# A change to a kernel

A Trainium2 kernel in raw Bass. Each change is traced through the code before it is run; then its result is given, and at the end why.

## The inputs

From the reference program:

~~~python
D_MODEL = 1024
BATCH = 1
SEQ = 512
DEPTH = 2
GRID_W = 64
CTX_LEN = 256
GROUP_W = D_MODEL // 4
D_MIX = 4 * GROUP_W
NA_HEADS = 4
NA_HD = GROUP_W // NA_HEADS
NA_KH = 8
NA_KW = 16
MLA_HEADS = 4
MLA_NOPE = 64
MLA_ROPE = 32
MLA_V = GROUP_W // MLA_HEADS
MLA_Q_RANK = 256
MLA_KV_RANK = 128
DIFF_HEADS = 4
DIFF_V = GROUP_W // DIFF_HEADS
DIFF_QK = DIFF_V // 2
SSD_D_INNER = GROUP_W
SSD_HD = 64
SSD_HEADS = SSD_D_INNER // SSD_HD
SSD_GROUPS = 2
SSD_STATE = 128
SSD_CONV = 5
SSD_CHUNK = 64
SSD_XBC = SSD_D_INNER + 2 * SSD_GROUPS * SSD_STATE
NA_IN = 3 * NA_HEADS * NA_HD
MLA_IN = MLA_Q_RANK + MLA_KV_RANK + MLA_ROPE
DIFF_IN = 2 * DIFF_HEADS * 2 * DIFF_QK + DIFF_HEADS * DIFF_V
SSD_IN = SSD_D_INNER + SSD_XBC + 2 * SSD_HEADS
N_IN = NA_IN + MLA_IN + DIFF_IN + SSD_IN
SPLIT_AT = [NA_IN, NA_IN + MLA_IN, NA_IN + MLA_IN + DIFF_IN]
ROPE_DIM = 32
ROPE_BASE = 10000.0
Q_BLOCK = 128
MOE_GROUPS = 4
MOE_EPG = 4
MOE_EXPERTS = MOE_GROUPS * MOE_EPG
MOE_TOP_K = 2
~~~

The reference program's inputs, by name, type and shape:

~~~text
x: float32 [1, 512, 1024]
c: float32 [1, 1024]
ctx: float32 [1, 256, 1024]
c_ctx: float32 [1024]
w_mod: float32 [2, 1024, 6144]
b_mod: float32 [2, 6144]
g_mix: float32 [2, 1024]
w_in: float32 [2, 1024, 2984]
w_out: float32 [2, 1024, 1024]
na_g_q: float32 [2, 64]
na_g_k: float32 [2, 64]
na_rel_bias: float32 [2, 4, 15, 31]
mla_g_qa: float32 [2, 256]
mla_w_qb: float32 [2, 256, 384]
mla_g_kva: float32 [2, 128]
mla_w_kvb: float32 [2, 128, 512]
mla_g_q: float32 [2, 96]
mla_g_k: float32 [2, 96]
diff_g_q: float32 [2, 32]
diff_g_k: float32 [2, 32]
diff_lambda: float32 [2, 4, 32]
diff_g_sub: float32 [2, 64]
ssd_conv_w: float32 [2, 5, 768]
ssd_conv_b: float32 [2, 768]
ssd_dt_bias: float32 [2, 2, 4]
ssd_a_log: float32 [2, 2, 4]
ssd_d: float32 [2, 2, 4]
ssd_g_norm: float32 [2, 256]
g_ffn: float32 [2, 1024]
moe_w_group: float32 [2, 1024, 4]
moe_b_group: float32 [2, 4]
moe_w_expert: float32 [2, 1024, 16]
moe_b_expert: float32 [2, 16]
moe_w_gate: float32 [2, 16, 1024, 512]
moe_w_up: float32 [2, 16, 1024, 512]
moe_w_down: float32 [2, 16, 512, 1024]
~~~

## The kernel

This version passes the check below. Parts that the changes do not touch are left out, as marked.

~~~python
from contextlib import ExitStack
import math
import numpy as np
import concourse.bass as bass
from concourse import mybir
ALU = mybir.AluOpType
ACT = mybir.ActivationFunctionType
AX = mybir.AxisListType
F32 = mybir.dt.float32
I32 = mybir.dt.int32
P = 128
D = 1024
DC = D // P
LAYERS = 2
# ... lines 15 to 39 left out
EXP, EPG, GROUPS, FF = 16, 4, 4, 512
# ... lines 41 to 89 left out
M_X = 0
M_GU = [A_B + DC * N, A_B + DC * N + 2 * DC * FF, A_F - 1048]
M_D = [M_GU[1] + 2 * DC * FF, M_GU[1] + 2 * DC * FF + FC * D]
M_Y = M_D[1] + FC * D
assert M_Y + 2 * D <= M_GU[2] and M_GU[2] + 2 * DC * FF <= ARENA
# ... lines 95 to 118 left out
    for L in range(LAYERS):
# ... lines 120 to 137 left out
def bc(ap, *free):
    return bass.AP(ap.tensor, ap.offset, [list(ap.ap[0])] + [list(x) for x in free])
# ... lines 140 to 146 left out
def build(nc, io, out):
    st = ExitStack()
    with st:
        sems = {}
        def S(name):
            if name not in sems:
                sems[name] = st.enter_context(nc.semaphore(name))
            return sems[name]
# ... lines 155 to 178 left out
        for nm, shape, dt in (("f_rows", (N + 1, D), F32),
                              ("y_rows", (NBMAX * P, D), F32), ("v_rows", (SEQ, GW), F32)):
            dram[nm] = nc.dram_tensor(nm, shape, dt).ap()
        hT = hT_[:, :].rearrange("p (c n) -> p c n", c=DC)
        def ar(off, n):
            return X[:, off:off + n]
# ... lines 185 to 225 left out
        MODN = 6 * D // 512
# ... lines 227 to 288 left out
        for L in range(LAYERS):
# ... lines 290 to 364 left out
        for L in range(LAYERS):
# ... lines 366 to 368 left out
        for L, dd, t in SU:
            YU.append(YU[-1] + (1 if t in out_tiles(L) else 0))
        ITEMS = [rank_items(L)[0] for L in range(LAYERS)]
        NI = [len(it) for it in ITEMS]
        I0 = [0, NI[0]]
        SUBS = [[(k, q) for k, it in enumerate(ITEMS[L]) for q in range(it[2])] for L in range(LAYERS)]
        NS = [len(x) for x in SUBS]
        G0 = [0, NS[0]]
        def subs_through(L, r):
            return G0[L] + sum(1 for k, _ in SUBS[L] if ITEMS[L][k][0] <= r)
        def first_sub(L, k):
            return SUBS[L].index((k, 0))
# ... lines 381 to 383 left out
        TAIL_ACT = [2 * TAIL_G[0], TAIL_G[1]]
        TAIL_E, TAIL_I = [EXP - 1, 12], [NI[0], 12]
        def ring_e(L, pos):
            return pos + 1 if pos >= TAIL_E[L] else pos
        def ring_i(L, k):
            return k + 1 if k >= TAIL_I[L] else k
        def item_par(L, k):
            return ring_i(L, k) % 2
        def parity_items(L, k):
            return sum(1 for l2 in range(L + 1) for j in range(NI[l2]) if item_par(l2, j) == item_par(L, k) and (l2 < L or j < k))
        def stores(L, par, k):
            return 4 * sum(1 for l2 in range(L + 1) for j in range(NI[l2]) if item_par(l2, j) == par and (l2 < L or j < k))
        def slot_loads(n, L, pos):
            return sum(1 for l2 in range(L + 1) for j in range(EXP - 1)
                       if ring_e(l2, j) % n == ring_e(L, pos) % n and (l2 < L or j <= pos))
        def slot_before(n, L, pos):
            r = ring_e(L, pos) - n
            return None if r == TAIL_E[L] else r - 1 if r > TAIL_E[L] else r
        def tail_at(per, L, lo, i, n):
            return per[L] * i + per[0] * lo + n if L else per[0] * i + n
        def tail_mark(L, what, n):
            order = [("gu", 0), ("gu", 1), ("ht", 0)]
            order += [("gu", 2), ("ht", 1), ("dn", 0), ("ht", 2), ("dn", 1), ("dn", 2)] if TAIL_G[L] == 3 else [("dn", 0), ("ht", 1), ("dn", 1)]
            return 2 * (L + 1) + 2 + order.index((what, n))
        def next_item(L, g):
# ... lines 409 to 414 stand in the diff
        silu_c = [ar(A_F + 8704, 32 * DC), ar(A_D + 4096, 32 * DC), ssd[:, 0:32 * DC]]
        def modrow(i):
            return ar(modrow_at[mod_part(i)][i % 2], 512)
        def mod_w(i):
            return ar(MOD_AT[i], 4096)
        rs = ar(A_F + 3264, N)
        wqb = ar(A_D, 768)
        wkvb = ar(A_D + XW, 512)
        sca = A_F + F_KM
        scs = A_F + F_KM + 3328
        nds = A_F + 8 * N
        def cT(t):
            return ar(scs + 384 * (t % 2), 384).rearrange("p (c n) -> p c n", c=3)
        def sq_m(t):
            return ar(scs + 768 + 768 * (t % 2), 768)
        def ncol(L, kind, n=P):
            return cols[0:n, COL_N + 4 * L + kind:COL_N + 4 * L + kind + 1]
        def att_cols(kind, u, k=0, n=4):
            a = 16 * kind + 4 * (u % 4) + (2 * k if ALLU[u][2] < CT else k)
            return att[:, a:a + n]
        def ratio_cols(u, n):
            return att[:, 48 + 2 * (u % 4):48 + 2 * (u % 4) + n]
        sq_dif = ar(A_D + 2048, NT * GW).rearrange("p (t d) -> p t d", t=NT)
        sq_scan = p[:, :, PSQ:PSQ + GW]
        near4 = ar(A_D, HEADS * 2 * NEAR).rearrange("p (h q n) -> p h q n", h=HEADS, q=2)
        wo_at = [A_E + c * D for c in range(3)] + [A_E + 4096 + c * D for c in range(3)] + [A_D, A_D + D]
# ... lines 441 to 451 left out
            return ar(sca + 1536 + 256 * (w % 2), 256)
        def xdte(w):
            return ar(sca + 2048 + 256 * (w % 2), 256)
        def state(dd):
            return ar(sca + 2560 + 256 * dd, 256)
        ytmp = ar(sca + 3072, 256)
        yacc = ar(A_RAW, NT * GW).rearrange("p (t d) -> p t d", t=NT)
        ftok = ar(A_F, 2 * D).rearrange("p (b n) -> p b n", b=2)
        wr = ar(A_F + 2 * D + N, DC * 32).rearrange("p (k n) -> p k n", k=DC)
        RT = A_F + 4 * D
        def r_(off, n):
            return ar(RT + off, n)
        r_lg = r_(0, 120).rearrange("p (t n) -> p t n", t=NT)
        r_oh = [r_(420, 96).rearrange("p (t e) -> p t e", t=NT), r_(516, 96).rearrange("p (t e) -> p t e", t=NT)]
        r_pre = r_(852, (NT + 1) * EXP).rearrange("p (t e) -> p t e", t=NT + 1)
        lgT = ar(A_F + 2 * D, N)
        oh_row = ar(A_F + 6 * D, TOPK * NT * P).rearrange("p (k t n) -> p k t n", k=TOPK, t=NT)
        oh_blk = ar(A_F + 6 * D + TOPK * NT * P, TOPK * NT * NBMAX).rearrange("p (k t n) -> p k t n", k=TOPK, t=NT)
        r_sel = r_(612, 96).rearrange("p (t e) -> p t e", t=NT)
        def r6(k):
            return r_(168 + 6 * k, 6)
        def xg(par):
            return ar(M_X + par * D, D)
        def xT(par):
            return ar(M_X + 2 * D + par * D, D)
# ... lines 477 to 485 stand in the diff
            return ar(M_GU[r % 3], 2 * DC * FF).rearrange("p (k n) -> p k n", k=DC)
        def gate_w(r):
            return gu_w(r)[:, :, 0:FF]
        def up_w(r):
            return gu_w(r)[:, :, FF:2 * FF]
        def down_w(r):
            return ar(M_D[r % 2], FC * D).rearrange("p (k n) -> p k n", k=FC)
        def gate_up_cols(r, c, q):
            return bc(ar(M_GU[r % 3] + 2 * c * FF + q * P, 1), (FF, 2), (1, P))
        def y_item(k):
            return dram["y_rows"][k * P:(k + 1) * P, :]
        def r12(i, k):
            return ar(M_GU[0] + (2 * (i % 4) + k) * D, D)
        def sq_tile(i):
            return ar(M_GU[1] + (i % 2) * D, D).rearrange("p (c n) -> p c n", c=DC)
        def w_diag(k, t):
            n = k * NT + t
            return rows[:, n * P:(n + 1) * P] if n < DC else ar(A_F + 7144 + (n - DC) * P, P)
        restok = ar(A_F, 4 * D).rearrange("p (b n) -> p b n", b=4)
        def residual(t):
            return hT[:, :, t * P:(t + 1) * P]
        gate_sub = ar(M_X + 4 * D + 14 * P, 2 * P)
        def y_pair(i, k):
            return ar(M_GU[1] + (2 * i + k) * D, D)
        def win_loads(L, j):
# ... lines 511 to 524 left out
        def _(sp):
            sp.dma_start(K[:, :], io["consts"]).then_inc(S("tables_in"), 16)
            sp.dma_start(cols[:, :], io["cols"]).then_inc(S("tables_in"), 16)
            for t in range(NT):
                src = io["ctx"][0, t * P:(t + 1) * P, :] if t < CT else io["x"][0, (t - CT) * P:(t - CT + 1) * P, :]
                sp.dma_start(ar(A_B + t * D, D), src).then_inc(S(f"x_in{t // 2}"), 16)
# ... lines 531 to 560 left out
            for L in range(LAYERS):
                if L:
                    sp.wait_ge(S("gu_ps"), subs_through(0, EXP - 3))
# ... lines 564 to 568 left out
                    sp.wait_ge(S("dn_ps"), G0[1])
# ... lines 570 to 608 left out
                for c0, c1 in ((0, 3), (3, 6), (6, 8)):
                    sp.dma_start(ar(wo_at[c0], (c1 - c0) * D).rearrange("p (k n) -> p k n", k=c1 - c0), wov[:, c0:c1, :]
# ... lines 611 to 627 left out
                def load_gate_up(pos):
                    e, r = expert_at(pos), ring_e(L, pos)
                    if pos >= 3:
                        q = slot_before(3, L, pos)
                        if q is None:
                            sp.wait_ge(S("xt_ps"), I0[L] + TAIL_I[L] + 1)
                        else:
                            sp.wait_ge(S("gu_ps"), subs_through(L, q))
                    sp.dma_start(gu_w(r), wgv[bass.ds(e, 1)].rearrange("e p k n -> p (e k) n")).then_inc(S(f"gu_in{r % 3}"), 16)
                def load_down(pos):
                    e, r = expert_at(pos), ring_e(L, pos)
                    if pos >= 2:
                        q = slot_before(2, L, pos)
                        if q is None:
                            sp.wait_ge(S("xt_ps"), I0[L] + TAIL_I[L] + 1)
                        else:
                            sp.wait_ge(S("dn_ps"), subs_through(L, q))
# ... lines 645 to 668 left out
                for pos in range(3, TAIL_E[L]):
                    load_gate_up(pos)
                    load_down(pos - 1)
                load_down(TAIL_E[L] - 1)
                lo, n_tail = tail_range(sp, L)
                with sp.Fori(0, n_tail) as i:
                    e = sp.value_load(blk_e[0:1, bass.ds(i + (RANKED - 1), 1)], min_val=0, max_val=EXP - 1)
                    sp.wait_ge(S("t_pe"), tail_at(TAIL_PE, L, lo, i, 2 * L + 1))
                    sp.dma_start(gu_w(TAIL_E[L]), wgv[bass.ds(e, 1)].rearrange("e p k n -> p (e k) n")).then_inc(S("t_gu"), 16)
                    sp.wait_ge(S("t_pe"), tail_at(TAIL_PE, L, lo, i, 2 * L + 2))
                    sp.dma_start(down_w(TAIL_E[L]), wdv[bass.ds(e, 1)].rearrange("e p k n -> p (e k) n")).then_inc(S("t_wd"), 16)
                for pos in range(TAIL_E[L], EXP - 1):
# ... lines 681 to 688 left out
        def _(pe):
            pe.wait_ge(S("tables_in"), 32)
            for t in range(NT):
# ... lines 692 to 695 left out
                for c in range(DC):
                    last = pe.transpose(PS[:, 2 * (t % 2) + c // 4, (c % 4) * P:(c % 4 + 1) * P],
                                        ar(A_B + t * D + c * P, P), ident)
# ... lines 699 to 1076 left out
                if L == 0:
                    pe.wait_ge(S("ftok_a"), OT0[L] + T)
                    for i in range(MOD_ROUTE, MOD_LATE):
                        mod_job(i)
                if L == LAYERS - 1:
                    pe.wait_ge(S("gates_ready"), 1)
                    for i, t in enumerate(tl[2:], 2):
                        residual_rows(i, t)
                fill_clock(2 if L else 7)
                pe.wait_ge(S("oh_ready"), L + 1)
                jobs_ = [(k, t) for k in range(TOPK) for t in range(T)]
                for n_, (k, t) in enumerate(jobs_):
                    last = pe.matmul(PS[:, 6, 0:NBMAX], oh_row[:, k, t, :], oh_blk[:, k, t, :], start=(n_ == 0),
                                     stop=(n_ == len(jobs_) - 1))
                last.then_inc(S("slot_ps"), 1)
                if L == 0:
                    for i in range(MOD_ROUTE, MOD_LATE):
                        mod_columns(i)
                fill_clock(6)
            def ranks(L):
                t0, T = out_tiles(L)[0], OTN[L]
                pe.wait_ge(S("sel_done"), L + 1)
                pe.matmul(PS[:, 5, t0 * EXP:NT * EXP], triU, r_sel[:, t0:, :], start=True, stop=False, skip_group_check=True)
                pe.matmul(PS[:, 5, t0 * EXP:NT * EXP], ones, r_pre[:, 0:T, :], start=False, stop=True, skip_group_check=True)
                pe.matmul(PS[:, 5, NT * EXP:(NT + 1) * EXP], ones, r_pre[:, T, :], start=True, stop=True).then_inc(S("rank_ps"), 1)
            def experts(L):
# ... lines 1103 to 1109 stand in the diff
                    pe.wait_ge(S(f"xg_in{item_par(L, k)}"), 16 * (parity_items(L, k) + 1))
                    if I0[L] + k > 0:
                        pe.wait_ge(S("xT_a"), I0[L] + k)
                        pe.wait_ge(S("xT_d"), I0[L] + k)
                    for c in range(DC):
                        last = pe.transpose(PS[:, c // 4, (c % 4) * P:(c % 4) * P + n], xg(item_par(L, k))[0:n, c * P:(c + 1) * P],
                                            ident[0:n, 0:n])
                    last.then_inc(S("xt_ps"), 1)
                def gate_up(g):
                    k, sub = SUBS[L][g]
                    r, part, _ = it[k]
                    if sub == 0:
                        pe.wait_ge(S("xT_a"), I0[L] + k + 1)
                        pe.wait_ge(S("xT_d"), I0[L] + k + 1)
                        if part == 0:
# ... lines 1125 to 1131 stand in the diff
                            last = pe.matmul(PS[32 * q:32 * q + 32, 2 + g % 2, 0:2 * P], xT(item_par(L, k))[:, a:a + SUB],
                                             gate_up_cols(ring_e(L, r), c, q), start=(c == 0), stop=(c == DC - 1))
                            if free and c == 0 and q == 0:
                                last.then_inc(S("t_pe"), 1)
                    last.then_inc(S("gu_ps"), 1)
                def h_transpose(g):
                    pe.wait_ge(S("h_done"), g0 + g + 1)
                    if g >= 2:
                        pe.wait_ge(S("hT_ev"), g0 + g - 1)
                    pe.transpose(PS[:, 4 + 3 * (g % 2), 0:P], hid_g(g), ident).then_inc(S("ht_ps"), 1)
                def down(g):
                    k, sub = SUBS[L][g]
                    r, part, _ = it[k]
                    wd = down_w(ring_e(L, r))
                    pe.wait_ge(S("hT_ev"), g0 + g + 1)
                    if sub == 0 and part == 0:
                        pe.wait_ge(S(f"wd_in{ring_e(L, r) % 2}"), 16 * slot_loads(2, L, r))
                    if g >= 2:
                        pe.wait_ge(S("y_a"), g0 + g - 1)
                    for c in range(FC):
# ... lines 1152 to 1180 stand in the diff
                    for c in range(DC):
                        for q in range(4):
                            a = c * P + s * SUB
                            last = pe.matmul(PS[32 * q:32 * q + 32, 2 + s % 2, 0:2 * P], xT(par)[:, a:a + SUB],
                                             gate_up_cols(TAIL_E[L], c, q), start=(c == 0), stop=(c == DC - 1))
                    last.then_inc(S("t_pe"), 1)
                def tail_h(s, i):
                    pe.wait_ge(S("t_dve"), tail_at(TAIL_DVE, L, lo, i, (2 + 2 * s)))
                    pe.transpose(PS[:, 4 + 3 * (s % 2), 0:P], hid_g(s), ident).then_inc(S("t_pe"), 1)
                def tail_down(s, i):
                    pe.wait_ge(S("t_dve"), tail_at(TAIL_DVE, L, lo, i, (3 + 2 * s)))
                    for c in range(FC):
                        for q in range(4):
                            last = pe.matmul(PS[32 * q:32 * q + 32, 5 + s % 2, 0:2 * P], hidT_g(s)[:, c * SUB:(c + 1) * SUB],
                                             wd[:, c, q * 2 * P:(q + 1) * 2 * P], start=(c == 0), stop=(c == FC - 1))
                    last.then_inc(S("t_pe"), 1)
                with pe.Fori(0, n_tail) as i:
                    pe.wait_ge(S("xT_a"), I0[L] + TAIL_I[L])
                    pe.wait_ge(S("xT_d"), I0[L] + TAIL_I[L])
                    pe.wait_ge(S("t_xg"), 16 * (i + lo) + 16)
                    pe.nop(nofuse=True)
                    for c in range(DC):
                        last = pe.transpose(PS[:, c // 4, (c % 4) * P:(c % 4) * P + n], xg(par)[0:n, c * P:(c + 1) * P], ident[0:n, 0:n])
                    last.then_inc(S("t_pe"), 1)
                    pe.wait_ge(S("t_dve"), tail_at(TAIL_DVE, L, lo, i, 1))
                    pe.wait_ge(S("t_gu"), 16 * (i + lo) + 16)
                    tail_gate_up(0)
                    tail_gate_up(1)
                    tail_h(0, i)
                    if G == 3:
                        tail_gate_up(2)
                        tail_h(1, i)
                    pe.wait_ge(S("t_wd"), 16 * (i + lo) + 16)
                    pe.wait_ge(S("y_a"), g0 + gt)
                    tail_down(0, i)
                    tail_h(G - 1, i)
                    tail_down(1, i)
                    if G == 3:
                        pe.wait_ge(S("t_act"), tail_at(TAIL_ACT, L, lo, i, 4))
                        tail_down(2, i)
                    pe.wait_ge(S("t_dve"), tail_at(TAIL_DVE, L, lo, i, TAIL_DVE[L]))
# ... lines 1222 to 1228 stand in the diff
                    if i > MOD_LATE:
                        mod_columns(i - 1)
                mod_columns(2 * MODN - 1)
                def tile_sums(t):
                    pe.wait_ge(S("sq_done"), sq_base(1, 0) + t + 1)
                    for c in range(DC):
                        last = pe.matmul(PS[:, 1 + 2 * (t % 2), (t // 2) * P:(t // 2 + 1) * P], ones, sq_tile(t)[:, c, :], start=(c == 0),
                                         stop=(c == DC - 1), skip_group_check=True)
                    last.then_inc(S("sq_used"), 1)
                pe.wait_ge(S("diag_ready"), 1)
                for t in range(NT):
                    pe.wait_ge(S(f"g_in{t % 4}"), 32 * (t // 4 + 1))
                    if t >= 2:
                        pe.wait_ge(S("hup"), t - 1)
                    for c in range(DC):
                        for k in range(TOPK):
                            last = pe.matmul(PS[:, 4 + 2 * (t % 2) + c // 4, (c % 4) * P:(c % 4 + 1) * P],
                                             r12(t, k)[:, c * P:(c + 1) * P], w_diag(k, t), start=(k == 0), stop=(k == TOPK - 1),
                                             skip_group_check=True)
                    last.then_inc(S("comb_ps"), 1)
                    if t:
                        tile_sums(t - 1)
                def first_tokens(m):
                    pe.wait_ge(S("win_in0"), win_loads(1, 0))
                    pe.wait_ge(S("aT_ready"), DC // 2 + 4)
                    for c in range(DC):
# ... lines 1255 to 1275 left out
        def _(act):
# ... lines 1277 to 1282 left out
            def tokens_in():
                for t in range(NT):
                    act.wait_ge(S(f"x_in{t // 2}"), 32)
                    act.activation(ar(A_RAW, D), ar(A_B + t * D, D), ACT.Square, accum_out=ss[:, t:t + 1]).then_inc(S("sq_x"), 1)
# ... lines 1287 to 1473 left out
            def attention(L):
# ... lines 1475 to 1497 left out
                def output(u):
# ... lines 1499 to 1503 left out
                    for dst, src, r in out_parts(u, o):
                        ins = act.activation(dst, src, ACT.Copy) if r is None else act.activation(dst, src, ACT.Copy, scale=r)
# ... lines 1506 to 1570 left out
            def experts(L):
                g0, it = G0[L], ITEMS[L]
                def x_evac(k):
                    n = SUB * it[k][2]
                    act.wait_ge(S("xt_ps"), I0[L] + k + 1)
                    act.activation(xT(item_par(L, k))[:, 0:512].rearrange("p (c n) -> p c n", c=4)[:, :, 0:n],
                                   PS[:, 0, :].rearrange("p (c n) -> p c n", c=4)[:, :, 0:n], ACT.Copy).then_inc(S("xT_a"), 1)
                def gate(g):
                    act.wait_ge(S("gu_ps"), g0 + g + 1)
                    if g >= 2:
                        act.wait_ge(S("h_done"), g0 + g - 1)
                    act.activation(silu_g(g), PS[:, 2 + g % 2, 0:P], ACT.Silu).then_inc(S("silu_done"), 1)
                def y_store(g):
                    k, sub = SUBS[L][g]
                    if L == 0:
                        act.wait_ge(S("dn_ps"), g0 + g + 1)
                        if sub == 0:
                            act.wait_ge(S(f"y_out{item_par(L, k)}"), 16 + 16 * stores(L, item_par(L, k), k))
                        act.activation(ysb(item_par(L, k))[:, sub * 256:(sub + 1) * 256], PS[:, 5 + g % 2, 0:256], ACT.Copy
                                       ).then_inc(S("y_a"), 1)
                    n = it[k][2]
                    if sub == n - 1:
                        act.wait_ge(S("y_a"), g0 + g + 1)
                        for q in range(4):
                            act.dma_start(y_item(k)[0:SUB * n, q * 256:(q + 1) * 256].rearrange("(b s) c -> s b c", s=SUB),
                                          ysb(item_par(L, k))[32 * q:32 * q + 32, 0:n * 256].rearrange("s (b c) -> s b c", c=256)
                                          ).then_inc(S(f"y_out{item_par(L, k)}"), 16)
# ... lines 1598 to 1614 stand in the diff
                    for s in range(G):
                        act.wait_ge(S("t_pe"), tail_at(TAIL_PE, L, lo, i, tail_mark(L, "gu", s)))
                        act.activation(silu_g(s), PS[:, 2 + s % 2, 0:P], ACT.Silu).then_inc(S("t_act"), 1)
                    if L == 0:
                        act.wait_ge(S(f"y_out{par}"), 16 + 16 * stores(L, par, TAIL_I[L]))
                        act.wait_ge(S("t_y"), 64 * (i + lo) + 1)
                        for s in range(G):
                            act.wait_ge(S("t_pe"), tail_at(TAIL_PE, L, lo, i, tail_mark(L, "dn", s)))
                            act.activation(ysb(par)[:, s * 256:(s + 1) * 256], PS[:, 5 + s % 2, 0:256], ACT.Copy).then_inc(S("t_act"), 1)
                    act.wait_ge(S("t_act"), tail_at(TAIL_ACT, L, lo, i, TAIL_ACT[L]))
                    act.wait_ge(S("t_dve"), tail_at(TAIL_DVE, L, lo, i, TAIL_DVE[L]))
                    for q in range(4):
                        act.dma_start(yt[bass.ds(i, 1)][:, :, :, q * 256:(q + 1) * 256].rearrange("t s b c -> s (t b) c"),
                                      ysb(par)[32 * q:32 * q + 32, 0:G * 256].rearrange("s (b c) -> s b c", c=256)
# ... lines 1629 to 1636 stand in the diff
                if L == 0:
                    cond_silu(0)
                    tokens_in()
                else:
                    tile_norm()
                in_proj(L)
                attention(L)
                if L == 0:
                    cond_silu(1)
                    cond_silu(2)
                mid_norm(L)
                rows_and_route(L)
                experts(L)
        @block.vector
        def _(dve):
            link = Chain(dve, S("dve_chain"))
            dve.wait_ge(S("tables_in"), 32)
            mul = ALU.mult
            for t in range(NT):
                dve.wait_ge(S("tok_ps"), t + 1)
                dve.tensor_copy(hT[:, 4:8, t * P:(t + 1) * P],
                                PS[:, 2 * (t % 2) + 1, :].rearrange("p (c n) -> p c n", c=4)).then_inc(S("tok_d"), 1)
            def mod_evac(i):
                dve.wait_ge(S("wmod_used"), 4 * (i + 1))
                if i >= 2:
                    dve.wait_ge(S("modc_ps"), i - 1)
# ... lines 1663 to 1680 left out
            def token_norm():
                s6 = ss[:, 0:NT]
                dve.wait_ge(S("sq_x"), NT)
                dve.tensor_scalar(s6, s6, 1.0 / D, EPS, mul, ALU.add).then_inc(S("var_done"), 1)
# ... lines 1685 to 1819 left out
            def attention(L):
# ... lines 1821 to 1875 left out
                def output(u):
# ... lines 1877 to 1881 left out
                    for dst, src, r in out_parts(u, o):
                        ins = dve.tensor_copy(dst, src) if r is None else dve.tensor_scalar(dst, src, r, None, mul)
# ... lines 1884 to 2033 left out
            def out_proj(L):
# ... lines 2035 to 2044 left out
                def variance(q):
                    a, b = OUT_SEGS[L][q]
                    dve.wait_ge(S("sq_used"), sq_base(L, 1) + DC * (q + 1))
                    dve.tensor_scalar(rs[:, a:b], PS[:, 6 + q, 0:b - a], 1.0 / D, EPS, mul, ALU.add).then_inc(S("var_done"), 1)
# ... lines 2049 to 2185 left out
                link(dve.tensor_tensor(ob, bc(blk, (NT, TOPK), (1, T), (0, NBMAX)), blocks_b, ALU.is_equal))
                link(dve.tensor_tensor(ob, ob, bc(K[:, C_TOK + t0:C_TOK + t0 + 1], (0, TOPK), (1, T), (0, NBMAX)), mul))
                dve.tensor_tensor(orow, bc(dst, (NT, TOPK), (1, T), (0, P)), bc(K[:, C_BLK:C_BLK + 1], (0, TOPK), (0, T), (1, P)),
                                  ALU.is_equal).then_inc(S("oh_ready"), 1)
                if L == 0:
                    for i in range(MOD_ROUTE, MOD_LATE):
                        mod_evac(i)
                dve.wait_ge(S("oh_ready"), L + 1)
                dve.wait_ge(S("slot_ps"), L + 1)
                dve.tensor_scalar(slots[:, :], PS[:, 6, 0:NBMAX], float(N), None, ALU.add).then_inc(S("slots_ready"), 1)
                dve.wait_ge(S("rt_exp"), L + 1)
                link(dve.tensor_reduce(s6(1), v24(120), AX.X, ALU.add))
                link(dve.reciprocal(s6(1), s6(1)))
                link(dve.tensor_scalar(s6(5), s6(4), 1.0, None, ALU.add))
                link(dve.reciprocal(s6(5), s6(5)))
                link(dve.tensor_tensor(wtok[:, t0:NT], s6(5), s6(1), mul))
                dve.tensor_tensor(wtok[:, NT + t0:2 * NT], wtok[:, t0:NT], s6(4), mul).then_inc(S("wtok_ready"), 1)
            def experts(L):
                g0, it = G0[L], ITEMS[L]
                def x_evac(k):
                    n = SUB * it[k][2]
                    dve.wait_ge(S("xt_ps"), I0[L] + k + 1)
                    dve.tensor_copy(xT(item_par(L, k))[:, 512:].rearrange("p (c n) -> p c n", c=4)[:, :, 0:n],
                                    PS[:, 1, :].rearrange("p (c n) -> p c n", c=4)[:, :, 0:n]).then_inc(S("xT_d"), 1)
                def up(g):
                    dve.wait_ge(S("silu_done"), g0 + g + 1)
# ... lines 2212 to 2219 stand in the diff
                    dve.wait_ge(S("dn_ps"), g0 + g + 1)
                    if sub == 0:
                        dve.wait_ge(S(f"y_out{item_par(L, k)}"), 16 + 16 * stores(L, item_par(L, k), k))
                        if k == TAIL_I[L] + 1:
                            dve.wait_ge(S("t_y"), 64 * (n_tail + lo) + 1)
                    dve.tensor_tensor(ysb(item_par(L, k))[:, sub * 256:(sub + 1) * 256], PS[:, 5 + g % 2, 0:256], gate_sub, mul
                                      ).then_inc(S("y_a"), 1)
                if L == LAYERS - 1:
                    dve.wait_ge(S("gates_ready"), 1)
                else:
                    for i in range(MOD_ROUTE, MOD_LATE):
                        mod_sum(i)
                    mod_scale(0, 4 * MOD_P, 48, [])
                    dve.wait_ge(S("wtok_ready"), 1)
                    for n0, n in ((0, DC), (DC, TOPK * NT - DC)):
                        v = w_diag(n0 // NT, n0 % NT)
                        last = dve.tensor_tensor(bc(v, (P, n), (1, P)), bc(ident, (0, n), (1, P)), bc(wtok[:, n0:n0 + 1], (1, n), (0, P)), mul)
                    last.then_inc(S("diag_ready"), 1)
                    mod_scale(1, 0, 4 * MOD_NORM, [0])
# ... lines 2239 to 2261 stand in the diff
                    dve.tensor_copy(xT(par).rearrange("p (c n) -> p c n", c=DC)[:, :, 0:n],
                                    PS[:, 0:2, :].rearrange("p b (c n) -> p (b c) n", c=4)[:, :, 0:n]).then_inc(S("t_dve"), 1)
                    for s in range(G):
                        dve.wait_ge(S("t_act"), tail_at(TAIL_ACT, L, lo, i, (1 + s)))
                        dve.tensor_tensor(hid_g(s), PS[:, 2 + s % 2, P:2 * P], silu_g(s), mul).then_inc(S("t_dve"), 1)
                        dve.wait_ge(S("t_pe"), tail_at(TAIL_PE, L, lo, i, tail_mark(L, "ht", s)))
                        dve.tensor_copy(hidT_g(s), PS[:, 4 + 3 * (s % 2), 0:P]).then_inc(S("t_dve"), 1)
                    if L == LAYERS - 1:
                        dve.wait_ge(S(f"y_out{par}"), 16 + 16 * stores(L, par, TAIL_I[L]))
                        dve.wait_ge(S("t_y"), 64 * (i + lo) + 1)
                        for s in range(G):
                            dve.wait_ge(S("t_pe"), tail_at(TAIL_PE, L, lo, i, tail_mark(L, "dn", s)))
                            dve.tensor_tensor(ysb(par)[:, s * 256:(s + 1) * 256], PS[:, 5 + s % 2, 0:256], gate_sub, mul
# ... lines 2275 to 2281 stand in the diff
                    if i > MOD_LATE:
                        mod_sum(i - 1)
                mod_sum(2 * MODN - 1)
                mod_scale(1, 4 * MOD_NORM, 48, [1])
                dve.memset(raw[:, :, 0:2], 0.0)
                dve.memset(raw[:, :, 2 + CTX:6 + CTX], 0.0)
                dve.memset(raw[:, :, RAWW - 2:RAWW], 0.0).then_inc(S("pads_ready"), 1)
                for i in range(NT + 1):
                    if i < NT:
                        dve.wait_ge(S("comb_ps"), i + 1)
                        s = 1 if i < CT else 0
                        for c in range(DC):
                            v = hT[:, c, i * P:(i + 1) * P]
                            last = dve.scalar_tensor_tensor(out=v, in0=PS[:, 4 + 2 * (i % 2) + c // 4, (c % 4) * P:(c % 4 + 1) * P],
                                                            scalar=mod4[:, 0, 40 + c, s:s + 1], in1=v, op0=mul, op1=ALU.add)
                        last.then_inc(S("hup"), 1)
                    if i:
                        t = i - 1
                        r = rs[:, t * P:(t + 1) * P]
                        dve.wait_ge(S("sq_used"), sq_base(1, 0) + i)
                        dve.tensor_scalar(r, PS[:, 1 + 2 * (t % 2), (t // 2) * P:(t // 2 + 1) * P], 1.0 / D, EPS, mul, ALU.add
                                          ).then_inc(S("var_done"), 1)
                        dve.wait_ge(S("sqrt_done"), var_base(1, 0) + i)
                        link(dve.reciprocal(r, r))
                        dve.wait_ge(S("hup"), i)
                        dve.tensor_tensor(aT[:, :, t * P:(t + 1) * P], hT[:, :, t * P:(t + 1) * P], bc(r, (0, DC), (1, P)), mul
# ... lines 2308 to 2330 left out
        def _(pool):
            pool.memset(zt[:, :], 0.0).then_inc(S("zeros"), 1)
            for L in range(LAYERS):
# ... lines 2334 to 2348 left out
                def token_rows(k):
                    n = SUB * ITEMS[L][k][2]
                    if k >= 2:
                        pool.wait_ge(S("xt_ps"), I0[L] + (k if TAIL_I[L] <= k <= TAIL_I[L] + 1 else k - 1))
# ... lines 2353 to 2355 left out
                for k in range(TAIL_I[L]):
                    token_rows(k)
                pool.wait_ge(S("xt_ps"), I0[L] + TAIL_I[L] - 1)
                lo, n_tail = tail_range(pool, L)
                n = TAIL_ROWS[L]
                with pool.Fori(0, n_tail) as i:
# ... lines 2362 to 2365 left out
                    pool.indirect_dma_start(
                        out=xg(TAIL_I[L] % 2)[0:n], out_offset=None, in_=dram["f_rows"],
                        in_offset=bass.IndirectOffsetOnAxis(ap=slot1[0:n, 0:1], axis=0)).then_inc(S("t_xg"), 16)
                for k in range(TAIL_I[L], NI[L]):
# ... lines 2370 to 2383 left out
def kernel(**inputs):
# ... lines 2385 to 2413 left out
    out = nc.dram_tensor("out", (1, SEQ, D), F32, kind="ExternalOutput").ap()
# ... lines 2415 to 2417 left out
~~~

## The check

Each version is built for the chip and then run in the instruction-level simulator with its race detector on. The run must end, and the outputs must be finite and agree with the reference within bounds. A version can fail by a data race, a semaphore race, a deadlock, NaN or inf, wrong values, a read of memory that it has not written, or a refusal by the build. The simulator fills memory that was never written with NaN and refuses most reads of bytes that still belong to an earlier tile.

## Change 1, to the kernel above

~~~diff
--- before.py
+++ after.py
@@ -409,6 +409,11 @@
             k, q = SUBS[L][g]
             n = ITEMS[L][k][2]
             return k + 1 if q == max(n - 2, 0) and k + 1 < NI[L] else None
+        def pair(g, ga, gb):
+            return [x for x in (g, g + 1) if ga <= x < gb]
+        def at_once(L, g, ga, gb):
+            k = next_item(L, g)
+            return (g - ga) % 2 == 0 and g + 1 < gb and k is not None and k != TAIL_I[L] and SUBS[L][g + 1] == (k, 0)
         OT0 = [0, NT]
         OTN = [NT, NT - CT]
         modrow_at = [(A_F + 8192, A_C + 12288), (A_F + 8128, A_F + 8640), (A_F + 8192, A_F + 8704)]
@@ -477,9 +482,9 @@
         def silu_g(g):
             return ar(M_X + 4 * D + (g % 2) * P, P)
         def hid_g(g):
-            return ar(M_X + 4 * D + 2 * P + (g % 2) * P, P)
+            return ar(M_X + 4 * D + 2 * P + (g % 4) * P, P)
         def hidT_g(g):
-            return ar(M_X + 4 * D + 4 * P + (g % 2) * P, P)
+            return ar(M_X + 4 * D + 6 * P + (g % 4) * P, P)
         def ysb(par):
             return ar(M_Y + par * D, D)
         def gu_w(r):
@@ -1103,7 +1108,7 @@
                 g0, it = G0[L], ITEMS[L]
                 if L == LAYERS - 1:
                     pe.wait_ge(S("ftok_a"), OT0[L] + 2 * OTN[L])
-                gu_free, wd_free = [subs_through(L, TAIL_E[L] - 3)], subs_through(L, TAIL_E[L] - 2)
+                gu_free, wd_free = subs_through(L, TAIL_E[L] - 3), subs_through(L, TAIL_E[L] - 2)
                 gt = first_sub(L, TAIL_I[L]) if TAIL_I[L] < NI[L] else NS[L]
                 def x_transposes(k):
                     n = SUB * it[k][2]
@@ -1125,7 +1130,7 @@
                             pe.wait_ge(S(f"gu_in{ring_e(L, r) % 3}"), 16 * slot_loads(3, L, r))
                     if g >= 2:
                         pe.wait_ge(S("h_done"), g0 + g - 1)
-                    free = g0 + g in gu_free or g0 + g - 2 == wd_free
+                    free = g0 + g == gu_free
                     for c in range(DC):
                         for q in range(4):
                             a = c * P + sub * SUB
@@ -1152,29 +1157,37 @@
                         for q in range(4):
                             last = pe.matmul(PS[32 * q:32 * q + 32, 5 + g % 2, 0:2 * P], hidT_g(g)[:, c * SUB:(c + 1) * SUB],
                                              wd[:, c, q * 2 * P:(q + 1) * 2 * P], start=(c == 0), stop=(c == FC - 1))
-                            if g == gt - 2 and g0 + g == wd_free and c == 0 and q == 0:
+                            if g0 + g == wd_free and c == 0 and q == 0:
                                 last.then_inc(S("t_pe"), 1)
                     last.then_inc(S("dn_ps"), 1)
                 def run(a, ga, gb):
                     x_transposes(a)
-                    for g in range(ga, gb):
-                        gate_up(g)
-                        k = next_item(L, g)
-                        if k is not None and k != TAIL_I[L]:
-                            x_transposes(k)
-                        if g > ga:
-                            h_transpose(g - 1)
-                        if g > ga + 1:
-                            down(g - 2)
-                def last_ones(gb):
-                    h_transpose(gb - 1)
-                    down(gb - 2)
-                    down(gb - 1)
+                    for g in range(ga, gb, 2):
+                        for x in pair(g, ga, gb):
+                            gate_up(x)
+                            if at_once(L, x, ga, gb):
+                                x_transposes(next_item(L, x))
+                        for x in pair(g, ga, gb):
+                            k = next_item(L, x)
+                            if k is not None and k != TAIL_I[L] and not at_once(L, x, ga, gb):
+                                x_transposes(k)
+                        for x in pair(g - 2, ga, gb):
+                            h_transpose(x)
+                        for x in pair(g - 4, ga, gb):
+                            down(x)
+                def last_ones(ga, gb):
+                    g = ga + (gb - ga + 1) // 2 * 2
+                    for x in pair(g - 2, ga, gb):
+                        h_transpose(x)
+                    for x in pair(g - 4, ga, gb):
+                        down(x)
+                    for x in pair(g - 2, ga, gb):
+                        down(x)
                 if L == 0:
                     pe.wait_ge(S("acol_ready"), 3)
                 run(0, 0, gt)
                 lo, n_tail = tail_range(pe, L)
-                last_ones(gt)
+                last_ones(0, gt)
                 par, n, G = TAIL_I[L] % 2, TAIL_ROWS[L], TAIL_G[L]
                 wd = down_w(TAIL_E[L])
                 def tail_gate_up(s):
@@ -1222,7 +1235,7 @@
                     pe.wait_ge(S("t_act"), tail_at(TAIL_ACT, L, lo, i, TAIL_ACT[L]))
                 if gt < NS[L]:
                     run(TAIL_I[L], gt, NS[L])
-                    last_ones(NS[L])
+                    last_ones(gt, NS[L])
             def combine():
                 for i in range(MOD_LATE, 2 * MODN):
                     mod_job(i)
@@ -1598,17 +1611,24 @@
                 gt = first_sub(L, TAIL_I[L]) if TAIL_I[L] < NI[L] else NS[L]
                 def run(a, ga, gb):
                     x_evac(a)
-                    for g in range(ga, gb):
-                        gate(g)
-                        k = next_item(L, g)
-                        if k is not None and k != TAIL_I[L]:
-                            x_evac(k)
-                        if g > ga + 1:
-                            y_store(g - 2)
+                    for g in range(ga, gb, 2):
+                        for x in pair(g, ga, gb):
+                            gate(x)
+                            if at_once(L, x, ga, gb):
+                                x_evac(next_item(L, x))
+                        for x in pair(g, ga, gb):
+                            k = next_item(L, x)
+                            if k is not None and k != TAIL_I[L] and not at_once(L, x, ga, gb):
+                                x_evac(k)
+                        for x in pair(g - 4, ga, gb):
+                            y_store(x)
+                def last_ones(ga, gb):
+                    g = ga + (gb - ga + 1) // 2 * 2
+                    for x in pair(g - 4, ga, gb) + pair(g - 2, ga, gb):
+                        y_store(x)
                 run(0, 0, gt)
                 lo, n_tail = tail_range(act, L)
-                y_store(gt - 2)
-                y_store(gt - 1)
+                last_ones(0, gt)
                 par, n, G = TAIL_I[L] % 2, TAIL_ROWS[L], TAIL_G[L]
                 yt = dram["y_rows"][NI[L] * P:NI[L] * P + (1 + N_OVER) * n, :].rearrange("(t b s) c -> t s b c", b=G, s=SUB)
                 with act.Fori(0, n_tail) as i:
@@ -1629,8 +1649,7 @@
                                       ).then_inc(S("t_y"), 16)
                 if gt < NS[L]:
                     run(TAIL_I[L], gt, NS[L])
-                    y_store(NS[L] - 2)
-                    y_store(NS[L] - 1)
+                    last_ones(gt, NS[L])
                 act.wait_ge(S("t_y"), 64 * (n_tail + lo) + 1)
                 act.sem_inc(S("y_all"), 1)
             for L in range(LAYERS):
@@ -2212,8 +2231,8 @@
                     dve.tensor_tensor(hid_g(g), PS[:, 2 + g % 2, P:2 * P], silu_g(g), mul).then_inc(S("h_done"), 1)
                 def h_evac(g):
                     dve.wait_ge(S("ht_ps"), g0 + g + 1)
-                    if g >= 2:
-                        dve.wait_ge(S("dn_ps"), g0 + g - 1)
+                    if g >= 4:
+                        dve.wait_ge(S("dn_ps"), g0 + g - 3)
                     dve.tensor_copy(hidT_g(g), PS[:, 4 + 3 * (g % 2), 0:P]).then_inc(S("hT_ev"), 1)
                 def y_gated(g):
                     k, sub = SUBS[L][g]
@@ -2239,23 +2258,30 @@
                 gt = first_sub(L, TAIL_I[L]) if TAIL_I[L] < NI[L] else NS[L]
                 def run(a, ga, gb):
                     x_evac(a)
-                    for g in range(ga, gb):
-                        up(g)
-                        k = next_item(L, g)
-                        if k is not None and k != TAIL_I[L]:
-                            x_evac(k)
-                        if g > ga:
-                            h_evac(g - 1)
-                        if L == LAYERS - 1 and g > ga + 1:
-                            y_gated(g - 2)
-                def last_ones(gb):
-                    h_evac(gb - 1)
+                    for g in range(ga, gb, 2):
+                        for x in pair(g, ga, gb):
+                            up(x)
+                            if at_once(L, x, ga, gb):
+                                x_evac(next_item(L, x))
+                        for x in pair(g, ga, gb):
+                            k = next_item(L, x)
+                            if k is not None and k != TAIL_I[L] and not at_once(L, x, ga, gb):
+                                x_evac(k)
+                        for x in pair(g - 2, ga, gb):
+                            h_evac(x)
+                        if L == LAYERS - 1:
+                            for x in pair(g - 4, ga, gb):
+                                y_gated(x)
+                def last_ones(ga, gb):
+                    g = ga + (gb - ga + 1) // 2 * 2
+                    for x in pair(g - 2, ga, gb):
+                        h_evac(x)
                     if L == LAYERS - 1:
-                        y_gated(gb - 2)
-                        y_gated(gb - 1)
+                        for x in pair(g - 4, ga, gb) + pair(g - 2, ga, gb):
+                            y_gated(x)
                 run(0, 0, gt)
                 lo, n_tail = tail_range(dve, L)
-                last_ones(gt)
+                last_ones(0, gt)
                 par, n, G = TAIL_I[L] % 2, TAIL_ROWS[L], TAIL_G[L]
                 with dve.Fori(0, n_tail) as i:
                     dve.wait_ge(S("t_pe"), tail_at(TAIL_PE, L, lo, i, 2 * L + 3))
@@ -2275,7 +2301,7 @@
                                               ).then_inc(S("t_dve"), 1)
                 if gt < NS[L]:
                     run(TAIL_I[L], gt, NS[L])
-                    last_ones(NS[L])
+                    last_ones(gt, NS[L])
             def combine():
                 for i in range(MOD_LATE, 2 * MODN):
                     mod_evac(i)
~~~

### Trace

1. Hunks in order.
- Helpers `pair` and `at_once` are added; no memory.
- `hid_g` goes from 2 to 4 slots at M_X+4D+2P..6P. `hidT_g` goes to 4 slots at 6P..10P.
- PE: `gu_free` becomes a number and `free = g0 + g == gu_free`. In `down` the `t_pe` increment is conditioned on `g0 + g == wd_free`.
- PE `run` goes by pairs: two gate_ups, x_transposes, two h_transposes (lag 2), two downs (lag 4). `last_ones(ga, gb)` is new.
- ACT `run` and `last_ones`: gates, x_evac, y_store at lag 4.
- DVE: `h_evac` waits `dn_ps >= g0+g-3` for g>=4; `run` and `last_ones` follow the same pairing.

2. Space. silu takes 0..2P, hid 2P..6P, hidT 6P..10P, and `gate_sub` sits at 14P..16P. No printed tensor lies in 6P..10P of that block, and 16P = 2D ends at M_X+6D, where gate_sub already ended. All are SBUF fp32 operands as before. Whether an omitted line uses 6P..14P is not visible.

3. Do all engines cover every sub once? Take ga=0, gb=7. The run trips are g=0,2,4,6 with pairs (0,1),(2,3),(4,5),(6). h_transposes are issued at g=2: 0,1; g=4: 2,3; g=6: 4,5. Downs are issued at g=4: 0,1; g=6: 2,3. `last_ones` has g = 0+(8//2)*2 = 8: h_transpose(6), down(4), down(5), down(6). For gb=6, g=6: h_transpose 4,5, down 2,3, down 4,5. With gb-ga of 1 or 2, pair(g-4) is filtered empty. DVE and ACT use the same formulas, so the counters advance in g order.

4. Is the next item transposed before its first gate_up? `next_item` fires at q = max(n-2,0).
- With n=4 fired at the first of a pair, the second is q=3 and the new item starts in the next pair.
- Fired at the second, the new item starts one sub into the next pair.
- With n=1 at the first of a pair, `SUBS[L][g + 1] == (k, 0)` makes `at_once` true and x_transposes stands between the two gate_ups; ACT does gate, x_evac, gate and DVE does up, x_evac, up.
- With n=1 at the second, it follows the pair.

An `at_once` item is excluded from the second loop, so nothing is issued twice. k == TAIL_I is skipped and starts through `run(TAIL_I[L], gt, NS[L])`.

5. xT has two slots. Does x_evac(k+1) overwrite item k-1 while it is being read? x_evac waits `xt_ps >= I0+k+2`; those transposes follow item k-1's gate_ups on PE. The Trainium skill's TensorE page states that matmuls start and complete in program order, which closes it. No transpose has moved earlier.

6. hid reuse: up(g) overwrites hid(g-4). Trip g=6: up(6) overwrites slot 2, last read by h_transpose(2). DVE ran h_evac(2) in trip 4 after `ht_ps >= g0+3`. up(7) overwrites slot 3; h_evac(3) was in the same trip 4. Ordered on DVE itself.

7. hidT reuse: h_evac(4) writes slot 0, read by down(0). The wait is `dn_ps >= g0 + 1`, so down(0) has completed. h_evac(7) waits for g0+4, down(3). The index matches four slots.

8. PSUM. gate_up(g) writes bank 2+g%2 after `h_done >= g0+g-1`, up(g-2), which itself follows the gate. The two ACT gates of a pair use different silu slots, and gate(g) waits on the same h_done. h_transpose alternates banks 4 and 7 with `hT_ev >= g0+g-1`. down alternates 5 and 6 with `y_a >= g0+g-1`. No bank is shared by two live uses.

9. Deadlock in the new order, L=1, trip g=8. PE gate_up(8) needs up(6), DVE trip 6. h_transpose(6) needs h_done 7 and h_evac(4), DVE trip 6. down(4) needs h_evac(4) and y_a for y(2), DVE trip 6. down(5) needs y(3), trip 6. DVE h_evac(6) needs down(2), PE trip 6; h_evac(7) needs down(3), PE trip 6. y_gated(4) needs down(4), PE trip 8, which needs nothing later. In `last_ones`, down(g-2) needs y(g-4): DVE issues h_evac of the last pair, then y_gated(g-4), whose down comes earlier on PE. No cycle.

y_gated at sub 0 of item k waits for the stores of the earlier items of its parity, before the tail through item k-2. With single-sub items, y_gated(5) needs the store of sub 3, which ACT issues one trip earlier. That closes too.

10. Weight loads: down now lags more. SP issues load_gate_up(pos) and then load_down(pos-1), so the gate weights of rank r come after load_down(r-2), which waits for the downs of rank r-4. gate_up(x) at the second of pair g has downs only through g-5 before it on PE, so ranks r-3..r-1 must hold at least 5 subs (4 when x is first). The former order needed 2. Three consecutive single-sub ranks r-3..r-1 would hang for a rank r from 4 through TAIL_E-1. Sizes come from `rank_items`, which is left out. Mean loads can be formed: 1536/16 = 96 rows at L=0 and 1024/16 = 64 at L=1, that is 3 and 2 subs; at L=1 this order matters only through rank 11, with 8..10 before it. Sums of 6 are likely, but not shown. The load of down(r) waits on gate_ups that run ahead, so it is not affected. After the tail, position 14 at L=1 has ring 15, and for its gate load slot_before gives None, a wait on xt_ps only; the order of the loads there is omitted.

11. `t_pe` counts. gu_free is the first sub of rank TAIL_E-2; its first gate matmul comes after every gate_up of TAIL_E-3, the previous holder of the gate slot (ring difference 3). wd_free is the first sub of rank TAIL_E-1; its first down matmul follows the downs of TAIL_E-2, the previous holder of the two-slot down ring. That sub is before gt (L=0: rank 14, gt=NS; L=1: rank 11), so `down` reaches it in run or in `last_ones`. Each fires once per layer, with the gate increment first. Two per layer agree with `2 * L + 1`, `2 * L + 2` and the tail's base 2(L+1). The increment sits on c=0, q=0, and dn_ps is on another matmul, so neither is lost. The old `g - 2` condition is gone, so there is no double count.

12. Tail. hid_g(s) and hidT_g(s) use slots 0..2. DVE's first tail wait is t_pe at 2L+3, PE's tail transposes, which follow every down of `last_ones`; the hidT writes are therefore safe. PE ends an iteration with waits on t_dve and t_act. At L=1 DVE waits for each "dn" mark before run 2 writes hidT. In run 2, h_evac(gt) waits dn_ps through gt-4, already met; tail reads were covered by the marks.

13. Layer change: h_evac(0..3) at L=1 has no dn_ps wait, but ht_ps of the new layer follows all of L=0's downs in PE order. hid's readers were all observed through ht_ps.

14. Weighing. Coverage, slot reuse, banks and the t_pe counts close. The remaining risk is step 10's hang, if ranks are very small, and an unseen tenant of 6P..10P. The riskiest new access is h_evac's write to the four-slot hidT, closed by `dve.wait_ge(S("dn_ps"), g0 + g - 3)`. The forecast is a pass.

Verdict before the run: it passes the check (chance of passing: 82 in 100).

### Result

The version passed the check. It also gave the right result on a Trainium2 chip.

## Why change 1 passed

A near version deadlocked:

~~~text
DeadlockException: Deadlock detected!
simulate(): machine quiescent with 7 timeline(s) still parked — deadlock:
  Core 0: PE waits for ACT, ACT waits for PE.
  The program has branches, so an instruction said to be still to come may never run.
  Core 0: PE is stuck at I-4743 (EventSemaphore, just before kernel.py:1134): xT_a (Sem206) is 6 and must be >= 7. ACT I-13139 (Activation, kernel.py:1584) would add 1, but comes 2 instructions after I-13136, where ACT is stuck; 26 more instructions would add to it.
[cut]
~~~

From that version to this one:

~~~diff
--- before.py
+++ after.py
@@ -412,4 +412,7 @@
         def pair(g, ga, gb):
             return [x for x in (g, g + 1) if ga <= x < gb]
+        def at_once(L, g, ga, gb):
+            k = next_item(L, g)
+            return (g - ga) % 2 == 0 and g + 1 < gb and k is not None and k != TAIL_I[L] and SUBS[L][g + 1] == (k, 0)
         OT0 = [0, NT]
         OTN = [NT, NT - CT]
@@ -1163,7 +1166,9 @@
                         for x in pair(g, ga, gb):
                             gate_up(x)
+                            if at_once(L, x, ga, gb):
+                                x_transposes(next_item(L, x))
                         for x in pair(g, ga, gb):
                             k = next_item(L, x)
-                            if k is not None and k != TAIL_I[L]:
+                            if k is not None and k != TAIL_I[L] and not at_once(L, x, ga, gb):
                                 x_transposes(k)
                         for x in pair(g - 2, ga, gb):
@@ -1610,7 +1615,9 @@
                         for x in pair(g, ga, gb):
                             gate(x)
+                            if at_once(L, x, ga, gb):
+                                x_evac(next_item(L, x))
                         for x in pair(g, ga, gb):
                             k = next_item(L, x)
-                            if k is not None and k != TAIL_I[L]:
+                            if k is not None and k != TAIL_I[L] and not at_once(L, x, ga, gb):
                                 x_evac(k)
                         for x in pair(g - 4, ga, gb):
@@ -2255,7 +2262,9 @@
                         for x in pair(g, ga, gb):
                             up(x)
+                            if at_once(L, x, ga, gb):
+                                x_evac(next_item(L, x))
                         for x in pair(g, ga, gb):
                             k = next_item(L, x)
-                            if k is not None and k != TAIL_I[L]:
+                            if k is not None and k != TAIL_I[L] and not at_once(L, x, ga, gb):
                                 x_evac(k)
                         for x in pair(g - 2, ga, gb):
~~~

The easiest place to break is the boundary after an item with one sub. There `next_item` fires on that very sub. If it is the first of a pair, the second `gate_up` belongs to the next item and waits for `xT_a` and `xT_d` at `I0[L] + k + 1`. The rule comes from the code: the next item's transposes and evacuations must stand before the second sub of that pair, here between the two. `at_once` detects this with `SUBS[L][g + 1] == (k, 0)`. PE then calls `x_transposes(next_item(L, x))` there, and ACT and DVE call `x_evac(next_item(L, x))`; `not at_once(...)` prevents a second issue.

The near version left them until after both subs. Its message has PE at I-4743 with `xT_a` 6, needing 7, which is item 6's wait in `gate_up`. ACT I-13139, which would add 1, stands behind I-13136, likely the gate of that same second sub, waiting for `gu_ps` from the stuck `gate_up`. PE's own `x_transposes(6)` also stood behind it. The printed part of the message names PE and ACT only; DVE's `xT_d` had the same order.

Elsewhere the lag of four is held by the four-slot `hidT_g` with `dve.wait_ge(S("dn_ps"), g0 + g - 3)`.

The trace in hindsight. Two reasons are inexact. In step 10 the load of down(r) waits by `dn_ps` on the downs of rank r-2 as well; these stand earlier on PE, so it is still not affected. In step 13 the tail's reads of hid are observed through `t_pe` (the "ht" marks), not `ht_ps`. Step 4 decided it: it took the one-sub item at the first place of a pair and found the mid-pair issue on PE, ACT and DVE, which is the difference from the deadlocked near version.

Two doubts rested on left-out lines. Step 2 could not see another user of 6P to 10P, and step 10 estimated sub counts because `rank_items` is not printed. Its bound recounts correctly: 5 subs in ranks r-3 to r-1, or 4 when x is first, against 2 before. The simulator pass and the right result on the chip settle both for this kernel's sizes; other sizes are not run.

To carry over. When a per-item software pipeline is regrouped into pairs, check the one-sub item at the first place of a pair: the next item's preparation must be issued before the second sub that waits for it, on each engine that takes part.
